# A change to a kernel

A Trainium2 kernel in raw Bass. Each change is traced through the code before it is run; then its result is given, and at the end why.

## The inputs

From the reference program:

~~~python
D_MODEL = 1024
BATCH = 1
SEQ = 1024
DEPTH = 2
DEC_BATCH = 8
DEC_SEQ = 8
PAST_LEN = 8192
PAGE_SIZE = 128
N_EVEN = (DEPTH + 1) // 2
N_ODD = DEPTH // 2
HEAD_DIM = 64
SB_HEADS = 8
SB_WIDTH = SB_HEADS * HEAD_DIM
SB_BLOCK = 128
SSM_WIDTH = D_MODEL // 2
SSM_GROUP = 16
SSM_GROUPS = SSM_WIDTH // SSM_GROUP
SSM_STATE = 64
DIL_PATTERNS = ((128, 1), (512, 4), (2048, 16))
DIL_HEADS = 4
DIL_WIDTH = DIL_HEADS * HEAD_DIM
DIL_BLOCK = 128
ML_HEADS = 4
ML_HEAD_DIM = 128
ML_WIDTH = ML_HEADS * ML_HEAD_DIM
ML_CHUNK = 64
D_FF = 4 * D_MODEL
ROPE_THETA = 10000.0
LN_EPS = 1e-5
DN_ALPHA = (2 * DEPTH) ** 0.25
DN_BETA = (8 * DEPTH) ** -0.25
EVEN_IN = 3 * SB_WIDTH + SSM_WIDTH
EVEN_OUT = SB_WIDTH + SSM_WIDTH
ODD_IN = 3 * len(DIL_PATTERNS) * DIL_WIDTH + 4 * ML_WIDTH + 2 * ML_HEADS
ODD_OUT = DIL_WIDTH + ML_WIDTH
kernel_name = "hybrid_sb_s5_dilated_mlstm_step"
~~~

The reference program's inputs, by name, type and shape:

~~~text
x_prompt: float32 [1, 1024, 1024]
x_sample: float32 [8, 8, 1024]
cache_sb_kv: float32 [1, 640, 128, 2, 8, 64]
state_ssm: float32 [1, 8, 2, 32, 64]
cache_dil0_kv: float32 [1, 8, 128, 2, 4, 64]
cache_dil1_kv: float32 [1, 8, 512, 2, 4, 64]
cache_dil2_kv: float32 [1, 8, 2048, 2, 4, 64]
state_mlstm_c: float32 [1, 8, 4, 128, 128]
state_mlstm_n: float32 [1, 8, 4, 128]
state_mlstm_m: float32 [1, 8, 4]
page_table: int32 [8, 64]
w_in_even: float32 [1, 1024, 2048]
w_out_even: float32 [1, 1024, 1024]
sb_bias: float32 [1, 8]
ssm_lambda_re: float32 [1, 32, 64]
ssm_lambda_im: float32 [1, 32, 64]
ssm_log_dt: float32 [1, 32]
ssm_b_re: float32 [1, 32, 64, 16]
ssm_b_im: float32 [1, 32, 64, 16]
ssm_c_re: float32 [1, 32, 16, 64]
ssm_c_im: float32 [1, 32, 16, 64]
ssm_d: float32 [1, 32, 16]
ssm_w_glu: float32 [1, 512, 512]
w_in_odd: float32 [1, 1024, 4360]
w_out_odd: float32 [1, 768, 1024]
mlstm_b_if: float32 [1, 2, 4]
ln_mix_g: float32 [2, 1024]
ln_mix_b: float32 [2, 1024]
ln_ffn_g: float32 [2, 1024]
ln_ffn_b: float32 [2, 1024]
ffn_w1: float32 [2, 1024, 4096]
ffn_w2: float32 [2, 4096, 1024]
~~~

## The kernel

This version passes the check below. Parts that the changes do not touch are left out, as marked.

~~~python
from contextlib import ExitStack
import numpy as np
import concourse.bass as bass
import concourse.mybir as mybir
F32 = mybir.dt.float32
I32 = mybir.dt.int32
F32R = mybir.dt.float32r
ALU = mybir.AluOpType
ACT = mybir.ActivationFunctionType
AX = mybir.AxisListType
P = 128
SEQ = 1024
DB, DS = 8, 8
NSMP = DB * DS
NT = SEQ + NSMP
D = 1024
KD = D // P
TT = 9
NTP = TT * P
# ... lines 20 to 23 left out
SBH, HD = 8, 64
PAGE, NPAGES = 128, 64
# ... lines 26 to 31 left out
class Kernel:
    def __init__(self, nc, io, ctx):
        self.nc, self.io, self.ctx = nc, io, ctx
        self.ident = ctx.enter_context(nc.sbuf_tensor("ident", [P, P], F32))
        self.eps = ctx.enter_context(nc.sbuf_tensor("eps", [P, 1], F32))
        self.sems, self.late = [], []
# ... lines 38 to 42 left out
    def new_xT(self, name, ctx):
        self.xT_at = next_left(self.nc)
        self.xT = ctx.enter_context(self.nc.sbuf_tensor(name, [P, KD, NT], F32))
    def high_xT(self, name):
        return self.nc.alloc_sbuf_tensor_at(name, [P, KD, NT], F32R, offset=self.xT_at)
    def sem(self, name):
        self.sems.append(self.nc.alloc_semaphore(name))
        return self.sems[-1]
    def late_sem(self, name, value):
        sem = self.nc.alloc_semaphore(name)
# ... lines 53 to 65 left out
    def __init__(self, K, name, shape, source, side="right", at=None):
        self.K, self.source, self.ctx = K, source, ExitStack()
# ... lines 68 to 83 left out
    def __init__(self, eng, sem, base=0):
        self.eng, self.sem, self.n, self.base = eng, sem, 0, base
# ... lines 86 to 89 left out
HALF = 256
# ... lines 91 to 93 left out
def turn_and_project(K, T, xH, xL, qT_at, uT_at, I, space):
    nc, io = K.nc, K.io
    w_in = io["w_in_even"][0].rearrange("(k p) n -> p k n", p=P)
    RING, PIECES, NB = 4, 4, 6
    PK = KD // PIECES
    with ExitStack() as ctx:
        sb = lambda name, shape, dt=F32: ctx.enter_context(nc.sbuf_tensor("pe_" + name, shape, dt))
        at = lambda name, offset, dt: nc.alloc_sbuf_tensor_at("pe_" + name, [P, KD, HALF], dt, offset=offset)
# ... lines 102 to 178 left out
        with nc.Block() as block:
            @block.sync
            def _(sp):
# ... lines 182 to 189 left out
                def store(t, kind):
# ... lines 191 to 193 left out
                    if kind == "v":
                        for s in range(2):
                            which, n = nth[(s, "v", t, 0, HALF)]
                            sp.wait_ge(copied[which], n)
                        sp.dma_start(rows[:, 1, :], T["v"][0:r, t, :]).then_inc(v_stored, 16)
                    else:
                        which, n = nth[(3, "kn", t, 0, 512)]
# ... lines 201 to 227 left out
            def _(g):
                g.memset(pad[:, :], 0.0).then_inc(padded, 1)
                g.wait_ge(padded, 1)
                for part in (xH, xL):
                    g.tensor_copy(part[:, :, NT:], pad[:, :].unsqueeze(1).to_broadcast([P, KD, NTP - NT])).then_inc(padded, 1)
# ... lines 233 to 243 left out
            def _(pe):
# ... lines 245 to 254 left out
                for i, u in enumerate(units):
# ... lines 256 to 262 left out
                    if i >= NB:
                        pe.wait_ge(copied[i % 2], (i - NB) // 2 + 1)
                    if kind == "kn":
                        r = rows_of(f)
                        if f == 0:
                            for which in range(2):
                                pe.wait_ge(copied[which], max(n for w, n in k_units if w == which))
                        for c in range(4):
                            mm = pe.transpose(banks[i % NB][0:r, c * P:(c + 1) * P], T["kT"][:, c, f * P:f * P + r], K.ident[:, :])
                    else:
                        for k in range(KD):
# ... lines 274 to 278 left out
                            for n, (p, q) in enumerate(((0, 0), (0, 1), (1, 0))):
                                mm = pe.matmul(banks[i % NB][:, 0:nn], a[p], b[q], start=(k == 0 and n == 0), stop=(k == KD - 1 and n == 2))
                    mm.then_inc(done, 1)
STEPS = NPAGES // 2
ROWS = SBH * DS
HW = SBH * HD
QUAD = 32
# ... lines 286 to 288 left out
PAIRS = P // 2
def row_blocks():
    return [(c, b, QUAD * c + 2 * DS * b, ROWS * b + 2 * DS * c) for c in range(4) for b in range(2)]
FACTOR_STEP = 10
class SampleInputs:
    def __init__(self, K, ctx):
        self.K = K
        sb = lambda name, shape, dt=F32: ctx.enter_context(K.nc.sbuf_tensor("si_" + name, shape, dt, side="right"))
# ... lines 297 to 306 left out
    def load(self, sp):
        io = self.K.io
        sp.dma_start(self.table[:, :], io["page_table"].rearrange("b n -> (b n)").rearrange("(a n) -> a n", a=1)).then_inc(self.table_loaded, 16)
        for c, b, at, src in row_blocks():
            for hh in range(2):
                p = at + DS * hh
                sp.dma_start(self.bias[p:p + DS, :], io["sb_bias"][0, 2 * c + hh:2 * c + hh + 1].partition_broadcast(DS)).then_inc(self.loaded, 16)
            sp.dma_start(self.mask[at:at + 2 * DS, :, :, :], io["c_smask"][:, src:src + 2 * DS].rearrange("m p a k -> p m a k")).then_inc(self.loaded, 16)
        sp.wait_ge(self.cleared, 2)
        for c, b, at, src in row_blocks():
# ... lines 317 to 328 left out
PIECE = 3
AHEAD = 2
def prompt_blocks():
    blocks = []
    for c in range(SBH // 2):
# ... lines 334 to 342 left out
def stick_both(K, T, I, factors):
    nc, io = K.nc, K.io
    blocks = prompt_blocks()
    NB, NU, CH = len(blocks), 2 * len(blocks), PIECE * P
    with ExitStack() as ctx:
        sb = lambda name, shape, dt=F32: ctx.enter_context(nc.sbuf_tensor("ss_" + name, shape, dt))
        more = sb("kv", [P, LOOSE, 4, 2 * HW])
        I.kv = [K.x[:, 0:4, :], K.x[:, 4:8, :]] + [more[:, i] for i in range(LOOSE)]
        kv, kv_loaded, bias, mask, hmask, sel = I.kv, I.kv_loaded, I.bias, I.mask, I.hmask, I.sel
        kT = sb("kT", [P, 4, 2, 2, PAIRS, 2])
# ... lines 353 to 364 stand in the diff
        ob = ctx.enter_context(nc.psum_tensor("ss_ob", [P, 512], F32))
        zp = [ctx.enter_context(nc.psum_tensor(f"ss_zp{hh}", [P, 512], F32)) for hh in range(2)]
        to = ctx.enter_context(nc.psum_tensor("ss_to", [P, 512], F32))
        op = to[:, CH:CH + P]
        S = {n: K.sem("ss_" + n) for n in (
# ... lines 370 to 389 stand in the diff
                    I.pages(sp, g)
            @block.tensor
            def _(pe):
                def turn_keys(g, j):
# ... lines 394 to 398 left out
                    for c in range(4):
                        mm = pe.transpose(turn_b[m % 3][:, c, :], kv[g % SLOTS][:, j, c * P:(c + 1) * P], K.ident[:, :])
                    mm.then_inc(S["k_turned"], 1)
# ... lines 402 to 407 stand in the diff
                        for c in range(4):
                            lo = QUAD * c
                            mm = pe.matmul(zb[lo:lo + QUAD, :], qbd[:, 2 * (g // STEPS) + b, c, :],
# ... lines 411 to 417 stand in the diff
                def values(g):
                    s = g % STEPS
                    pe.wait_ge(S["wT_ready"], g + 1)
                    if s == 0 and g == 0:
                        pe.wait_ge(S["newacc"], 1)
                    elif s == 0:
                        pe.wait_ge(S["om"], g // STEPS)
                    for r in range(2):
                        for b in range(2):
                            for c in range(4):
                                lo = QUAD * c
                                mm = pe.matmul(ob[lo:lo + QUAD, b * P:(b + 1) * P], wT[:, r * P + lo:r * P + lo + QUAD],
# ... lines 430 to 433 left out
                def gather(i):
                    pe.wait_ge(S["om"], i + 1)
                    flat = sel[:, :, :].rearrange("p a b -> p (a b)")
                    for n, part in enumerate((om[:, 0, :], om[:, 1, :], newacc[:, i, :])):
                        mm = pe.matmul(wb[:, 0:8 * DS], part, flat, start=(n == 0), stop=(n == 2))
                    mm.then_inc(S["sel"], 1)
                def prompt_scores(k):
                    c, qb, b0, b1 = blocks[k]
                    n = (b1 - b0) * P
                    if k >= 1:
                        pe.wait_ge(p_read, 2 * k)
# ... lines 445 to 460 stand in the diff
                        mm = pe.transpose(to[:, n:n + P], pz[:, u % 2, n:n + P], K.ident[:, :])
                    mm.then_inc(p_turned, 1)
# ... lines 463 to 469 stand in the diff
                        for hh in range(2):
                            lo, h = HD * hh, 2 * c + hh
# ... lines 472 to 479 stand in the diff
                    for b in range(2):
                        for c in range(4):
                            lo = QUAD * c
# ... lines 483 to 499 stand in the diff
                    t = tick(g)
                    if g < NSTEP:
                        turn_keys(g, 0)
                        turn_keys(g, 1)
                    if t - 2 < NU:
# ... lines 505 to 509 left out
                        turn_weights(g - 1)
                    if t % 2 == 0 and t // 2 < NB:
# ... lines 512 to 523 stand in the diff
                step = Chain(v, S["dve"])
                flat = lambda t: t.rearrange("p a b -> p (a b)")
                def copy_keys(g, j):
                    v.wait_ge(S["k_turned"], 4 * g + j + 1)
                    if g >= 1:
                        v.wait_ge(S["logits"], g)
                    v.tensor_copy(kT[:, :, j // 2, :, :, j % 2],
# ... lines 531 to 546 stand in the diff
                        v.wait_ge(S["sel"], i)
                    v.tensor_tensor(om[:, :, :], ob[:, 0:2 * P].rearrange("p (a b) -> p a b", a=2), hmask[:, :, :], ALU.mult).then_inc(S["om"], 1)
                def keep_outputs(i):
                    v.wait_ge(S["sel"], i + 1)
                    v.tensor_copy(K.xT[:, 0:4, SEQ + i * (2 * DS):SEQ + (i + 1) * (2 * DS)],
                                  wb[:, 0:8 * DS].rearrange("p (a b) -> p a b", a=4)).then_inc(S["out"], 1)
                def prompt_left(u):
# ... lines 554 to 571 stand in the diff
                    v.wait_ge(p_out, k + 1)
                    if first(k):
                        v.tensor_copy(home, op).then_inc(p_kept, 1)
                    else:
# ... lines 576 to 606 stand in the diff
                    step(v.tensor_tensor_scan(ln_[:, bp, 1:NSMP][:, ::-1], ln_[:, bp, 1:NSMP][:, ::-1],
                                              none[:, 0:1].to_broadcast([P, NSMP - 1]), 1.0, ALU.mult, ALU.add))
# ... lines 609 to 633 stand in the diff
                        next(space, None)
                    if t < NU:
                        prompt_left(t)
                    if t % 2 == 1 and 0 <= (t - 5) // 2 < NB:
                        prompt_keep((t - 5) // 2)
                assert next(space, "over") == "over"
                take_outputs(DB // 2 - 1)
# ... lines 641 to 667 stand in the diff
            def _(a):
                flat = lambda t: t.rearrange("p a b -> p (a b)")
                def copy_keys(g, j):
                    a.wait_ge(S["k_turned"], 4 * g + j + 1)
                    if g >= 1:
                        a.wait_ge(S["logits"], g)
                    a.activation(kT[:, :, j // 2, :, :, j % 2],
                                 turn_b[(4 * g + j) % 3][:, :, :].rearrange("p c (q a) -> p c a q", a=2), ACT.Copy).then_inc(k_copied[0], 1)
# ... lines 676 to 685 stand in the diff
                    if g >= 1:
                        a.wait_ge(S["pv_done"], g)
                    a.activation(wT[:, :], wb, ACT.Copy).then_inc(S["wT_ready"], 1)
                def prompt_kept(u):
                    n, h = width(u), 2 * blocks[u // 2][0] + u % 2
                    a.wait_ge(p_logits, u // 2 + 1)
                    if u >= 3:
                        a.wait_ge(p_weights, u - 2)
                    a.activation(pl[:, u % 3, CH - n:CH], zp[u % 2][:, 0:n], ACT.Sigmoid, bias=pless[:, h:h + 1], scale=-HD ** -0.5).then_inc(p_left, 1)
                def prompt_share(u):
                    n, h = width(u), 2 * blocks[u // 2][0] + u % 2
                    if u >= 2:
                        a.wait_ge(p_turned, u - 1)
                    a.activation(pz[:, u % 2, 0:n], zp[u % 2][:, 0:n], ACT.Sigmoid, bias=pbias[:, h:h + 1], scale=HD ** -0.5).then_inc(p_read, 1)
                def prompt_copy(u):
                    k, n = u // 2, width(u)
                    a.wait_ge(p_turned, u + 1)
                    if k >= 2:
                        a.wait_ge(p_out, k - 1)
                    a.activation(pwT[:, u % 4, 0:n], to[:, 0:n], ACT.Copy).then_inc(p_copied[0], 1)
                a.activation(K.xT[:, 1, :], T["qT"][:, 1, :], ACT.Copy).then_inc(moved[0], 1)
                a.activation(K.xT[:, 3, :], T["qT"][:, 3, :], ACT.Copy).then_inc(moved[0], 1)
# ... lines 708 to 714 stand in the diff
                a.activation(flat(ln_[:, :, :]), flat(zn[:, :, :]), ACT.Sigmoid, bias=less[:, :], scale=-HD ** -0.5).then_inc(S["nkept"], 1)
                a.wait_ge(S["nkept"], 1)
                a.activation(flat(zn[:, :, :]), flat(zn[:, :, :]), ACT.Sigmoid, bias=bias[:, :], scale=HD ** -0.5).then_inc(S["nsh"], 1)
# ... lines 718 to 721 left out
                for g in range(NSTEP + 1):
# ... lines 723 to 726 left out
                        next(space)
                    if g < NSTEP:
                        copy_keys(g, 0)
# ... lines 730 to 736 stand in the diff
                        prompt_share(t)
SG, SC, SS = 32, 16, 64
SJ = SG * SS // P
# ... lines 740 to 751 left out
class SpaceInputs:
    def __init__(self, K, ctx):
        self.K = K
        sb = lambda name, shape: ctx.enter_context(K.nc.sbuf_tensor("s5i_" + name, shape, F32, side="right"))
        self.lam, self.ldt, self.ssm_d = sb("lam", [P, 2, SJ]), sb("ldt", [P, SJ]), sb("d", [P, 4])
        self.bn = sb("bn", [P, 2, SJ, SC])
        self.loaded = K.nc.alloc_semaphore("s5i_ld")
    LOADS = 7
    def load(self, sp):
        io, ld = self.K.io, self.loaded
        flat = lambda n: io[n][0].rearrange("g p -> (g p)").rearrange("(j p) -> p j", p=P)
        with self.K.nc.allow_non_contiguous_dma(reason="small"):
            sp.dma_start(self.lam[:, 0, :], flat("ssm_lambda_re"), allow_slow_non_contiguous=True).then_inc(ld, 16)
            sp.dma_start(self.lam[:, 1, :], flat("ssm_lambda_im"), allow_slow_non_contiguous=True).then_inc(ld, 16)
            for half in range(2):
                src = io["ssm_log_dt"][0].rearrange("(j a) -> a j", a=2)[half]
                sp.dma_start(self.ldt[half * SS:(half + 1) * SS, :], src.partition_broadcast(SS), allow_slow_non_contiguous=True).then_inc(ld, 16)
            for r, n in enumerate(("ssm_b_re", "ssm_b_im")):
                sp.dma_start(self.bn[:, r], io[n][0].rearrange("(j a) p c -> (a p) j c", a=2)).then_inc(ld, 16)
            sp.dma_start(self.ssm_d[:, :], io["ssm_d"][0].rearrange("(q g) c -> (g c) q", q=4), allow_slow_non_contiguous=True).then_inc(ld, 16)
class SpaceFactors:
    def __init__(self, K, I, ctx):
        self.K, self.I = K, I
        sb = lambda name, shape: ctx.enter_context(K.nc.sbuf_tensor("s5f_" + name, shape, F32))
        self.cf, self.pw = sb("cf", [P, 24, SJ]), sb("pw", [P, 2, LC + 1, SJ])
        self.bb, self.tmpb = sb("bb", [P, 2, SJ, SC]), sb("tmpb", [P, SJ, SC])
        self.E = K.xT[:, 4:8, :].rearrange("p a b -> p (a b)")[:, 0:2 * SJ * NCH].rearrange("p (r j k) -> p r j k", r=2, j=SJ)
        self.m8 = self.cf[:, 3, :]
        self.dt_set, self.lrdt_set, self.mag_set, self.red_set, self.trig_set, self.own = (
            K.sem("s5f_" + n) for n in ("dt", "lrdt", "mag", "red", "trig", "own"))
# ... lines 782 to 797 left out
    def vector(self, v):
        (dt, lrdt, mag, m8, den, rden, am1, t0, t1, t2, gr, gi, th, n_, red, ab, sn, cs_) = self.parts()
        lr, li, own = self.I.lam[:, 0, :], self.I.lam[:, 1, :], self.own
# ... lines 801 to 803 left out
        step = Chain(v, own)
        tt = lambda o, x, y, op: step(v.tensor_tensor(o, x, y, op))
        ts = lambda o, x, s1, s2, o1, o2=None: step(v.tensor_scalar(o, x, s1, s2, o1, o2) if o2 is not None else v.tensor_scalar(o, x, s1, None, o1))
        def beside(ins):
            ins.then_inc(own, 1)
# ... lines 809 to 892 left out
def state_space(K, T, I, F):
    nc, io = K.nc, K.io
    uT = T["uT"]
    K.sems.append(I.loaded)
    with ExitStack() as ctx:
        sb = lambda name, shape, dt=F32: ctx.enter_context(nc.sbuf_tensor("s5_" + name, shape, dt))
# ... lines 899 to 925 left out
        S = {n: K.sem("s5_" + n) for n in ("h0ld", "cld", "padz", "kz", "caz", "own", "wr", "wi",
                                           "cturn", "cS", "hturn", "h0", "wturn", "bT", "kd", "KT", "xd", "xc", "cat", "ca",
                                           "tapped", "rin", "pin", "scan", "pback", "Hset", "Hn", "yd", "yc", "lastr", "fin", "fturn", "osem", "sto")}
        pw, bb, m8, E = F.pw, F.bb, F.m8, F.E
        halves = [(SS * a, slice(SC * a, SC * a + SC)) for a in range(2)]
        with nc.Block() as block:
# ... lines 932 to 994 left out
            def _(v):
                own = S["own"]
# ... lines 997 to 1190 left out
def gate_and_project(K, T, ahead):
    nc, io = K.nc, K.io
    GATES = [(0, 1), (1, 2), (3, 3), (6, 2)]
    NG = len(GATES)
    with ExitStack() as ctx:
        sb = lambda name, shape: ctx.enter_context(nc.sbuf_tensor("gp_" + name, shape, F32))
# ... lines 1197 to 1203 left out
        with nc.Block() as block:
# ... lines 1205 to 1209 left out
            def _(v):
# ... lines 1211 to 1215 left out
                def weigh(s):
                    v.wait_ge(sig, s + 1)
                    v.tensor_tensor(y[:, :, tokens(s)], uT[:, :, tokens(s)], sq[:, :, tokens(s)], ALU.mult).then_inc(gelu, 1)
# ... lines 1219 to 1254 left out
def project_and_norm(K, tag, weights, kt, residual, gain, bias, high_part, low, ahead, given=None, high_w=None):
    nc, io = K.nc, K.io
    LAG = 2
    with ExitStack() as ctx:
        sb = lambda name, shape: ctx.enter_context(nc.sbuf_tensor(f"{tag}_{name}", shape, F32))
# ... lines 1260 to 1271 left out
        with nc.Block() as block:
# ... lines 1273 to 1289 left out
            def _(pe):
# ... lines 1291 to 1322 left out
                def early(u):
# ... lines 1324 to 1444 left out
KF = FC // P
# ... lines 1446 to 1455 left out
def feed_forward(K, tag, layer, xH, xL, first_w1, gain, bias, rows, ahead=None):
    nc, io = K.nc, K.io
# ... lines 1458 to 1460 left out
    flat = lambda ap: ap.rearrange("p a b -> p (a b)")
    HSLOTS = 3
    with ExitStack() as ctx:
        sb = lambda name, shape, dt=F32: ctx.enter_context(nc.sbuf_tensor(f"{tag}_{name}", shape, dt))
# ... lines 1465 to 1477 left out
        hh, hl = sb("hh", [P, 2, KF, NTP], F32R), sb("hl", [P, 2, KF, SEQ], F32R)
# ... lines 1479 to 1505 left out
        first = lambda i, c: isinstance(i, int) and i == 0 and c == 0
# ... lines 1507 to 1786 left out
WINDOWS = ((128, 1), (512, 4), (2048, 16))
# ... lines 1788 to 1796 left out
    r, at = t * P // (SEQ // step), t * P % (SEQ // step)
    return slice(at * step + r, (at + P - 1) * step + r + 1, step)
def dilated_project(K, G, g, weights, ahead):
    nc, io = K.nc, K.io
# ... lines 1801 to 1804 left out
    with ExitStack() as ctx:
        sb = lambda name, shape: ctx.enter_context(nc.sbuf_tensor(tag + name, shape, F32))
# ... lines 1807 to 1816 left out
        ld, qk_done, v_done, products, rotated, v_copied, turned, copied, v_stored, q_kept = (
            K.sem(tag + n) for n in ("ld", "qk", "v", "ab", "rot", "vc", "trn", "cp", "vs", "qkp"))
# ... lines 1819 to 1823 left out
        def stores(t):
            if t == TT - 1:
                return [(slice(0, NSMP), out_s[:, :, :])]
            first = SEQ - min(window, SEQ)
# ... lines 1828 to 1952 left out
def dilated_both(K, G, g, weights, ahead):
    nc, io = K.nc, K.io
# ... lines 1955 to 1959 left out
    NTL = SEQ // P
    before = [tile_tokens(g - 1, t).start >= tile_step(g - 1) for t in range(NTL)]
    with ExitStack() as ctx:
        sb = lambda name, shape: ctx.enter_context(nc.sbuf_tensor(tag + name, shape, F32))
# ... lines 1964 to 1977 left out
        ld, qk_done, v_done, products, rotated, v_copied, turned, copied, v_stored, q_kept = (
            K.sem(tag + n) for n in ("ld", "qk", "v", "ab", "rot", "vc", "trn", "cp", "vs", "qkp"))
        mask_ld, logits, z_ready, m_ready, exps, probs, lse_ready, w_turned, pT_ready, out_done, o_copied, l_turned, l_copied, dv, lg = (
# ... lines 1981 to 1987 left out
        def stores(t):
            if t == TT - 1:
                return [(slice(0, NSMP), out_s[:, :, :])]
            first = SEQ - min(window, SEQ)
# ... lines 1992 to 2230 left out
        mm = pe.matmul(bank[:, 0:nn], w[:, k, at:at + P], xT[:, k, n0:n0 + nn], start=(k == 0), stop=(k == KD - 1))
    return mm
DECAYED = 3 + 1 + 3 + 1 + 2 + 3
def last_prompt_and_rows(K, G, weights, next_weights, first_keys):
    nc, io = K.nc, K.io
    tag, g = "dl_", 2
    qkT, vd, oT, lseT = G["qkT"][g % 2], G["vd"][g % 2], G["oT"][g], G["lseT"][g]
    NTL, ZN = SEQ // P, 3
# ... lines 2239 to 2242 left out
    with ExitStack() as ctx:
        sb = lambda name, shape: ctx.enter_context(nc.sbuf_tensor(tag + name, shape, F32))
# ... lines 2245 to 2251 left out
        mask_ld, logits, z_ready, m_ready, exps, probs, lse_ready, w_turned, pT_ready, out_done, o_copied, l_turned, l_copied, own, lg = (
            K.sem(tag + n) for n in ("mld", "lgt", "z", "m", "e", "p", "lse", "t", "pT", "o", "oc", "lt", "lc", "dv", "lg"))
        at = [K.x_at]
# ... lines 2255 to 2260 left out
        gs, before, end_m, ends, one, m_out, wo = (row(n, [MH, NSMP]) for n in ("gs", "bf", "em", "ends", "one", "mo", "wo"))
        R = row("R", [P, NT])
        ld, pe_s, dv, ac, st, zeroed = (K.sem("mr_" + n) for n in ("ld", "pe", "dv", "ac", "st", "zero"))
# ... lines 2264 to 2504 left out
def dilated_combine(K, tag, oT, lse, cT, slices, beside=None):
    nc, io = K.nc, K.io
    ntok = cT.shape[2]
    with ExitStack() as ctx:
        sb = lambda name, shape: ctx.enter_context(nc.sbuf_tensor(tag + name, shape, F32))
# ... lines 2510 to 2512 left out
        ld, dv, e_, wr, br, us, centred, summed, logs, normed = (
            K.sem(tag + n) for n in ("ld", "dv", "e", "wr", "br", "us", "cen", "sum", "log", "nrm"))
        units = [(pair, n0, nn) for n0, nn in slices for pair in range(2)]
        NS, tokens = len(slices), lambda s: slice(slices[s][0], slices[s][0] + slices[s][1])
        if beside:
            mkT, first_keys, w_keys, w_next = beside
            key_b = [ctx.enter_context(nc.psum_tensor(f"{tag}k{i}", [P, 512], F32)) for i in range(2)]
            keys_done, keys_kept, moved = (K.sem(tag + n) for n in ("kd", "kk", "mv"))
# ... lines 2521 to 2612 left out
MH, MD = 4, 128
# ... lines 2614 to 2617 left out
MSLAB = 256
def mlstm_project(K, G, first_slab):
    nc, io = K.nc, K.io
# ... lines 2621 to 2639 left out
    early = min(i for i, u in enumerate(units) if u[1] == "kn")
    keys_done = max(i for i, u in enumerate(units) if u[1] == "k") + 1
    NB = 4
# ... lines 2643 to 2652 left out
        sb = lambda name, shape: ctx.enter_context(nc.sbuf_tensor("mp_" + name, shape, F32))
# ... lines 2654 to 2683 left out
        q_out, mask_ld, mult, red, pv = (K.sem("mp_" + n) for n in ("qo", "mk", "mu", "red", "pv"))
# ... lines 2685 to 2985 left out
def mlstm_states(K, G, ahead):
    nc, io = K.nc, K.io
    mqT, mkT, kn, ve, og, Mrow, cols, wold = (G[n] for n in ("mqT", "mkT", "kn", "ve", "og", "Mrow", "cols", "wold"))
    units = [(c, h) for c in range(NCK) for h in range(MH)]
    NU = len(units)
    W, L, RING = MD + 1, TT - 1, 4
    STEPS = NU + 5
    PER = NU // MH
    GROUPS = [(0, 3), (3, 6), (6, 8)]
# ... lines 2995 to 2998 left out
        sb = lambda name, shape: ctx.enter_context(nc.sbuf_tensor("mc_" + name, shape, F32))
# ... lines 3000 to 3021 left out
        ld, sc, ex, er, pr, nd, hr, ht, hc, kwr, ud, cu, dv, fin, c_done, c0 = (
            K.sem("mc_" + n) for n in ("ld", "sc", "ex", "er", "pr", "nd", "hr", "ht", "hc", "kw", "ud", "cu", "dv", "fin", "cd", "c0"))
        sto = K.late_sem("mc_sto", 48)
        n_scaled, masked, dil_kept, m_ld = K.sem("mc_nsc"), K.sem("mc_masked"), K.sem("mc_dk"), [K.sem(f"mc_m{c}") for c in range(RING)]
        s_ld, tin, cin, s_sc, ms_, s_ex, s_pr, s_nd, ur, s_hr, s_ht, s_hc, pre, to, co, s_sto, nin, kr, pd = (
            K.sem("ms_" + n) for n in ("ld", "tin", "cin", "sc", "ms", "ex", "pr", "nd", "ur", "hr", "ht", "hc", "pre",
                                       "to", "co", "sto", "nin", "kr", "pd"))
# ... lines 3029 to 3354 left out
def program(nc, io):
    with ExitStack() as ctx:
        K = Kernel(nc, io, ctx)
        with ExitStack() as even:
# ... lines 3359 to 3363 left out
            with ExitStack() as attn:
                T = {"uT": uT}
                T["kT"] = attn.enter_context(nc.sbuf_tensor("kT", [P, 4, NT], F32, side="right"))
                T["v"] = attn.enter_context(nc.sbuf_tensor("v_sb", [P, TT, 512], F32, side="right"))
                with ExitStack() as split:
                    T["qT"] = split.enter_context(nc.sbuf_tensor("qT", [P, 4, NT], F32, side="right"))
# ... lines 3370 to 3388 left out
            with nc.sbuf_tensor("po0_wh1", [P, 4, D], F32R) as second:
# ... lines 3390 to 3393 left out
        weights = group_weights(K, 0, K.x_at)
# ... lines 3395 to 3405 left out
        kept, kept_at = ctx.enter_context(ExitStack()), next_left(nc)
# ... lines 3407 to 3480 left out
        self.high = self.ctx.enter_context(K.nc.sbuf_tensor(f"w1h_{layer}", [P, KD, FC], F32R, side="left"))
        self.low_at = next_left(K.nc)
        self.low = self.ctx.enter_context(K.nc.sbuf_tensor(f"w1l_{layer}", [P, KD, FC], F32R, side="left"))
        self.high_set, self.low_set, self.early = K.sem(f"w1h_{layer}"), K.sem(f"w1l_{layer}"), K.sem(f"w1e_{layer}")
# ... lines 3485 to 3498 left out
def group_weights(K, g, at=None):
# ... lines 3500 to 3538 left out
    own = [j <= i, (j <= i) & ((i - j) % (WINDOWS[2][1] // tile_step(2)) == 0)]
# ... lines 3540 to 3566 left out
    arrays, io = {}, {}
# ... lines 3568 to 3570 left out
        io[name] = nc.dram_tensor(f"in_{name}", a.shape, _mybir.dt.from_np(a.dtype), kind="ExternalInput").ap()
    for name, a in constants().items():
        arrays[name] = a
        io[name] = nc.dram_tensor(name, a.shape, _mybir.dt.from_np(a.dtype), kind="ExternalInput").ap()
    for name, shape in _OUTS:
        io[name] = nc.dram_tensor(f"out_{name}", shape, _mybir.dt.float32, kind="ExternalOutput").ap()
# ... lines 3577 to 3579 left out
~~~

## The check

Each version is built for the chip and then run in the instruction-level simulator with its race detector on. The run must end, and the outputs must be finite and agree with the reference within bounds. A version can fail by a data race, a semaphore race, a deadlock, NaN or inf, wrong values, a read of memory that it has not written, or a refusal by the build. The simulator fills memory that was never written with NaN and refuses most reads of bytes that still belong to an earlier tile. The race detector takes semaphore waits and drains, with what follows from them, as order. Queue order serves between TensorE's matmuls and transposes, except in the row-tile case below; on another engine it does not order a compute instruction's write after an earlier compute instruction's read, whatever the distance. It also counts as data races, when nothing orders them, two engines on one PSUM bank and 32-partition quadrant, reads included; two matmuls from different row tiles of one tiling mode into one bank and quadrant; and two Pool instructions in which different Q7 cores both read or both write the same 16 partitions, the cores being counted from each operand's start partition. A wait on an engine's compute instruction covers its earlier compute instructions. Most reads of SBUF or PSUM bytes last written under another tensor's name are refused, padding included.

## Change 1, to the kernel above

~~~diff
--- before.py
+++ after.py
@@ -353,12 +353,14 @@
         z, l, left = sb("z", [P, 2 * PAGE]), sb("l", [P, 2 * PAGE + 1]), sb("left", [P, 2, 2 * PAGE + 1])
         w, wT = sb("w", [P, 2, PAIRS, 2]), sb("wT", [P, 2 * PAGE])
         qbd = sb("qbd", [P, DB, 4, QUAD])
-        hide, pbias, pless = sb("hide", [P, P]), sb("pbias", [P, SBH]), sb("pless", [P, SBH])
+        hidden, seen = sb("hidden", [P, CH]), sb("seen", [P, CH])
+        pbias, pless = sb("pbias", [P, SBH]), sb("pless", [P, SBH])
         less, none, carry0 = sb("less", [P, 1]), sb("none", [P, 1]), sb("carry0", [P, 4])
-        zn, ln_, wnT = sb("zn", [P, 4, NSMP]), sb("ln", [P, 4, NSMP]), sb("wnT", [NSMP, 4, P])
+        zn, ln_ = sb("zn", [P, 4, NSMP]), sb("ln", [P, 4, NSMP])
         newacc, om = sb("newacc", [P, 4, P]), sb("om", [P, 2, P])
         pair = om[:, 0, :]
         pwT, pl, pz = sb("pwT", [P, 4, CH]), sb("pl", [P, 3, CH + 1]), sb("pz", [P, 2, CH])
+        wnT = pwT[0:NSMP, 2:4, :].rearrange("p a b -> p (a b)")[:, 0:4 * P].rearrange("p (a b) -> p a b", a=4)
         turn_b = [ctx.enter_context(nc.psum_tensor(f"ss_tk{i}", [P, 4, P], F32)) for i in range(3)]
         zw = ctx.enter_context(nc.psum_tensor("ss_zw", [P, 512], F32))
         zb, wb = zw[:, 0:2 * PAGE], zw[:, 2 * PAGE:4 * PAGE]
@@ -370,20 +372,22 @@
             "set", "qbd", "zn", "dve", "wn", "wnt", "wntc", "pvn", "newacc", "k_turned", "logits",
             "share", "kept", "summed", "weights", "w_turned", "wT_ready", "pv_done", "om", "sel", "out", "znc", "nkept", "nsh")}
         k_copied = [K.sem("ss_kca"), K.sem("ss_kcv")]
-        p_loaded, p_logits, p_left, p_read, p_summed, p_carried, p_weights, p_turned, p_out, p_kept, p_set = (
-            K.sem("sp_" + n) for n in ("ld", "lg", "left", "read", "sum", "car", "w", "trn", "out", "kept", "set"))
+        p_loaded, p_logits, p_left, p_read, p_summed, p_carried, p_weights, p_turned, p_out, p_kept, p_set, p_seen, p_masks = (
+            K.sem("sp_" + n) for n in ("ld", "lg", "left", "read", "sum", "car", "w", "trn", "out", "kept", "set", "seen", "masks"))
         p_copied = [K.sem("sp_tca"), K.sem("sp_tcv")]
         moved = [K.sem("sp_mva"), K.sem("sp_mvv")]
-        QBD = 1 + 16
+        QBD = 1 + 4
         END = STEPS - 1
         width = lambda u: P * (blocks[u // 2][3] - blocks[u // 2][2])
         first = lambda k: blocks[k][3] == blocks[k][1] + 1
         tick = lambda g: g + AHEAD
+        copier = lambda u: int(first(u // 2))
+        copies = lambda which, u: sum(copier(n) == which for n in range(u + 1))
         with nc.Block() as block:
             @block.sync
             def _(sp):
                 sp.dma_start(pbias[:, :], io["sb_bias"][0].partition_broadcast(P)).then_inc(p_loaded, 16)
-                sp.dma_start(hide[:, :], io["c_strict_neg"]).then_inc(p_loaded, 16)
+                sp.dma_start(hidden[:, CH - P:CH], io["c_strict"]).then_inc(p_loaded, 16)
                 for g in range(NSTEP):
                     if g >= SLOTS:
                         sp.wait_ge(S["pv_done"], g - SLOTS + 1)
@@ -402,6 +406,8 @@
                 def scores(g):
                     for which in range(2):
                         pe.wait_ge(k_copied[which], 2 * g + 2)
+                    if g == 0:
+                        pe.wait_ge(S["znc"], 1)
                     if g >= STEPS and g % STEPS == 1:
                         pe.wait_ge(S["out"], g // STEPS)
                     for b in range(2):
@@ -411,7 +417,7 @@
                                            kT[:, c, b, :, :, :], start=(b == 0), stop=(b == 1))
                     mm.then_inc(S["logits"], 1)
                 def turn_weights(g):
-                    pe.wait_ge(S["weights"], 2 * (g + 1))
+                    pe.wait_ge(S["weights"], g + 1)
                     for r in range(2):
                         mm = pe.transpose(wb[:, r * P:(r + 1) * P], w[:, r, :, :].rearrange("p q a -> p (q a)"), K.ident[:, :])
                     mm.then_inc(S["w_turned"], 1)
@@ -445,16 +451,15 @@
                     for hh in range(2):
                         lo = HD * hh
                         mm = pe.matmul(zp[hh][:, 0:n], K.xT[lo:lo + HD, c, qb * P:(qb + 1) * P],
-                                       T["kT"][lo:lo + HD, c, b0 * P:b1 * P], start=True, stop=not first(k))
-                    if first(k):
-                        for hh in range(2):
-                            mm = pe.matmul(zp[hh][:, n - P:n], K.ident[:, :], hide[:, :], start=False, stop=True)
+                                       T["kT"][lo:lo + HD, c, b0 * P:b1 * P], start=True, stop=True)
                     mm.then_inc(p_logits, 1)
                 def prompt_turn(u):
                     k = u // 2
                     pe.wait_ge(p_weights, u + 1)
+                    if u == 0:
+                        pe.wait_ge(p_masks, 1)
                     if u >= 1:
-                        pe.wait_ge(p_copied[(u - 1) % 2], (u - 1) // 2 + 1)
+                        pe.wait_ge(p_copied[copier(u - 1)], copies(copier(u - 1), u - 1))
                     if k >= 2:
                         pe.wait_ge(p_kept, k - 1)
                     for n in range(0, width(u), P):
@@ -463,7 +468,7 @@
                 def prompt_values(k):
                     c, qb, b0, b1 = blocks[k]
                     for which in range(2):
-                        pe.wait_ge(p_copied[which], min(k + 2, NB))
+                        pe.wait_ge(p_copied[which], copies(which, min(2 * k + 3, NU - 1)))
                     if k >= 1:
                         pe.wait_ge(p_kept, k)
                     for i in range(b1 - b0):
@@ -472,8 +477,20 @@
                             mm = pe.matmul(op[lo:lo + HD, :], T["v"][:, b0 + i, h * HD:(h + 1) * HD],
                                            pwT[:, (2 * k + hh) % 4, i * P:(i + 1) * P], start=(i == 0), stop=(i == b1 - b0 - 1))
                     mm.then_inc(p_out, 1)
+                def turn_new():
+                    pe.wait_ge(S["wn"], 1)
+                    for bp in range(4):
+                        mm = pe.transpose(ob[0:NSMP, bp * P:(bp + 1) * P], zn[:, bp, :], K.ident[:, :])
+                    mm.then_inc(S["wnt"], 1)
+                def values_new():
+                    pe.wait_ge(S["wntc"], 1)
+                    for bp in range(4):
+                        for c in range(4):
+                            lo = QUAD * c
+                            mm = pe.matmul(ob[lo:lo + QUAD, bp * P:(bp + 1) * P], wnT[:, bp, lo:lo + QUAD],
+                                           T["v"][0:NSMP, TT - 1, c * P:(c + 1) * P], start=True, stop=True)
+                    mm.then_inc(S["pvn"], 1)
                 pe.wait_ge(moved[1], 1)
-                pe.wait_ge(p_loaded, 32)
                 prompt_scores(0)
                 pe.wait_ge(S["qbd"], QBD)
                 for bp in range(4):
@@ -483,17 +500,8 @@
                             mm = pe.matmul(zb[lo:lo + QUAD, bp * NSMP:(bp + 1) * NSMP], qbd[:, 2 * bp + b, c, :],
                                            T["kT"][:, c, SEQ:NT], start=(b == 0), stop=(b == 1))
                 mm.then_inc(S["zn"], 1)
-                pe.wait_ge(S["wn"], 1)
-                for bp in range(4):
-                    mm = pe.transpose(to[0:NSMP, bp * P:(bp + 1) * P], zn[:, bp, :], K.ident[:, :])
-                mm.then_inc(S["wnt"], 1)
-                pe.wait_ge(S["wntc"], 1)
-                for bp in range(4):
-                    for c in range(4):
-                        lo = QUAD * c
-                        mm = pe.matmul(ob[lo:lo + QUAD, bp * P:(bp + 1) * P], wnT[:, bp, lo:lo + QUAD],
-                                       T["v"][0:NSMP, TT - 1, c * P:(c + 1) * P], start=True, stop=True)
-                mm.then_inc(S["pvn"], 1)
+                pe.wait_ge(p_loaded, 32)
+                pe.transpose(to[:, 0:P], hidden[:, CH - P:CH], K.ident[:, :]).then_inc(p_seen, 1)
                 pe.wait_ge(moved[0], 2)
                 pe.wait_ge(moved[1], 2)
                 for g in range(NSTEP + 1):
@@ -512,12 +520,16 @@
                         prompt_scores(t // 2)
                     if t % 2 == 1 and 0 <= (t - 5) // 2 < NB:
                         prompt_values((t - 5) // 2)
+                    if g == 0:
+                        turn_new()
                     if g >= 1:
                         values(g - 1)
                     if g > STEPS and g < NSTEP and g % STEPS == 1:
                         gather(g // STEPS - 1)
                     if g < NSTEP:
                         scores(g)
+                    if g == 0:
+                        values_new()
                 gather(DB // 2 - 1)
             @block.vector
             def _(v):
@@ -531,16 +543,16 @@
                                   turn_b[(4 * g + j) % 3][:, :, :].rearrange("p c (q a) -> p c a q", a=2)).then_inc(k_copied[1], 1)
                 def left_before(g):
                     v.wait_ge(S["kept"], g + 1)
-                    if g >= 2:
-                        v.wait_ge(S["weights"], 2 * (g - 1))
                     before = left[:, (g - 1) % 2, 0:1] if g % STEPS else carry0[:, g // STEPS:g // STEPS + 1]
-                    late, early = slice(PAGE, 2 * PAGE + 1), slice(0, PAGE)
-                    v.tensor_tensor_scan(left[:, g % 2, late][:, ::-1], l[:, late][:, ::-1], none[:, 0:1].to_broadcast([P, PAGE + 1]),
+                    v.tensor_tensor_scan(left[:, g % 2, ::-1], l[:, ::-1], none[:, 0:1].to_broadcast([P, 2 * PAGE + 1]),
                                          before, ALU.mult, ALU.add).then_inc(S["summed"], 1)
-                    v.wait_ge(S["summed"], 2 * g + 1)
-                    v.tensor_tensor_scan(left[:, g % 2, early][:, ::-1], l[:, early][:, ::-1], none[:, 0:1].to_broadcast([P, PAGE]),
-                                         left[:, g % 2, PAGE:PAGE + 1], ALU.mult, ALU.add).then_inc(S["summed"], 1)
-                    v.wait_ge(S["summed"], 2 * g + 2)
+                    v.wait_ge(S["summed"], g + 1)
+                def weigh(g):
+                    v.wait_ge(S["share"], g + 1)
+                    if g >= 1:
+                        v.wait_ge(S["w_turned"], g)
+                    v.tensor_tensor(w[:, :, :, :], z[:, :].rearrange("p (a q r) -> p r q a", a=2, r=2),
+                                    left[:, g % 2, 1:2 * PAGE + 1].rearrange("p (a q r) -> p r q a", a=2, r=2), ALU.mult).then_inc(S["weights"], 1)
                 def take_outputs(i):
                     v.wait_ge(S["pv_done"], STEPS * (i + 1))
                     if i >= 1:
@@ -554,18 +566,18 @@
                     n, i = width(u), u % 3
                     v.wait_ge(p_left, u + 1)
                     own = pl[:, i, CH - n:CH][:, ::-1]
-                    before = 1.0 if first(u // 2) else pl[:, i, CH:CH + 1]
-                    v.tensor_tensor_scan(own, own, none[:, 0:1].to_broadcast([P, n]), before, ALU.mult, ALU.add).then_inc(p_summed, 1)
-                    v.wait_ge(p_summed, u + 1)
-                    if u >= 1:
-                        v.wait_ge(p_weights, u)
-                    v.tensor_copy(pl[:, (u + 2) % 3, CH:CH + 1], pl[:, i, CH - n:CH - n + 1]).then_inc(p_carried, 1)
+                    if first(u // 2):
+                        v.tensor_tensor_scan(own, own, hidden[:, CH - n:CH][:, ::-1], 1.0, ALU.mult, ALU.max).then_inc(p_summed, 1)
+                    else:
+                        v.wait_ge(p_carried, u - 1)
+                        v.tensor_tensor_scan(own, own, none[:, 0:1].to_broadcast([P, n]), pl[:, i, CH:CH + 1],
+                                             ALU.mult, ALU.add).then_inc(p_summed, 1)
                 def prompt_copy(u):
                     k, n = u // 2, width(u)
                     v.wait_ge(p_turned, u + 1)
                     if k >= 2:
                         v.wait_ge(p_out, k - 1)
-                    v.tensor_copy(pwT[:, u % 4, 0:n], to[:, 0:n]).then_inc(p_copied[1], 1)
+                    v.tensor_tensor(pwT[:, u % 4, 0:n], to[:, 0:n], seen[:, CH - n:CH], ALU.mult).then_inc(p_copied[1], 1)
                 def prompt_keep(k):
                     c, qb, b0, b1 = blocks[k]
                     home = K.xT[:, c, qb * P:(qb + 1) * P]
@@ -576,31 +588,34 @@
                         v.wait_ge(p_kept, k)
                         v.tensor_tensor(home, home, op, ALU.add).then_inc(p_kept, 1)
                 v.tensor_copy(K.xT[:, 0, :], T["qT"][:, 0, :]).then_inc(moved[1], 1)
-                v.memset(qbd[:, :, :, :].rearrange("p a b c -> p (a b c)"), 0.0).then_inc(S["qbd"], 1)
                 v.wait_ge(S["qbd"], 1)
-                for c in range(4):
-                    for hh in range(2):
-                        lo = HD * hh
-                        for b in range(2):
-                            at = 2 * DS * b + DS * hh
-                            v.tensor_copy(qbd[lo:lo + HD, b::2, c, at:at + DS],
-                                          T["qT"][lo:lo + HD, c, SEQ:NT].rearrange("p (b s) -> p b s", b=DB)[:, b::2, :]).then_inc(S["qbd"], 1)
-                v.tensor_copy(K.xT[:, 2, :], T["qT"][:, 2, :]).then_inc(moved[1], 1)
+                for hh in range(2):
+                    lo = HD * hh
+                    for b in range(2):
+                        at = 2 * DS * b + DS * hh
+                        v.tensor_copy(qbd[lo:lo + HD, b::2, :, at:at + DS],
+                                      T["qT"][lo:lo + HD, :, SEQ:NT].rearrange("p c (b s) -> p b c s", b=DB)[:, b::2, :, :]).then_inc(S["qbd"], 1)
                 v.memset(none[:, :], 0.0).then_inc(S["set"], 1)
                 v.memset(l[:, 2 * PAGE:2 * PAGE + 1], 1.0).then_inc(S["set"], 1)
                 v.wait_ge(p_loaded, 32)
                 v.tensor_scalar(pless[:, :], pbias[:, :], -1.0, None, ALU.mult).then_inc(p_set, 1)
                 v.wait_ge(I.loaded, 16 * I.LOADS)
                 v.tensor_scalar(less[:, :], bias[:, :], -1.0, None, ALU.mult).then_inc(S["set"], 1)
+                v.tensor_copy(K.xT[:, 2, :], T["qT"][:, 2, :]).then_inc(moved[1], 1)
+                v.memset(hidden[:, 0:CH - P], 0.0).then_inc(p_set, 1)
+                v.memset(seen[:, 0:CH - P], 1.0).then_inc(p_set, 1)
                 v.wait_ge(moved[0], 2)
                 v.wait_ge(moved[1], 2)
-                v.wait_ge(S["qbd"], QBD)
                 v.memset(pl[:, :, CH:CH + 1], 1.0).then_inc(p_set, 1)
                 v.wait_ge(S["zn"], 1)
                 v.tensor_tensor(flat(zn[:, :, :]), zb, flat(mask[:, 1]), ALU.add).then_inc(S["znc"], 1)
                 step(v.tensor_tensor(pair, hmask[:, 0, :], hmask[:, 1, :], ALU.add))
-                v.wait_ge(S["set"], 2)
-                v.wait_ge(p_set, 2)
+                v.wait_ge(p_seen, 1)
+                v.tensor_copy(seen[:, CH - P:CH], to[:, 0:P]).then_inc(p_masks, 1)
+                v.tensor_scalar(hidden[:, CH - P:CH], hidden[:, CH - P:CH], -1.0, 1.0, ALU.mult, ALU.add).then_inc(p_masks, 1)
+                v.wait_ge(p_masks, 2)
+                v.wait_ge(S["set"], 3)
+                v.wait_ge(p_set, 4)
                 prompt_left(0)
                 v.wait_ge(S["nkept"], 1)
                 for bp in range(4):
@@ -609,25 +624,28 @@
                 step(v.tensor_tensor(carry0[:, :], ln_[:, :, 0], ln_[:, :, 1], ALU.mult))
                 v.wait_ge(S["nsh"], 1)
                 v.tensor_tensor(zn[:, :, 0:NSMP - 1], zn[:, :, 0:NSMP - 1], ln_[:, :, 1:NSMP], ALU.mult).then_inc(S["wn"], 1)
-                v.wait_ge(S["wnt"], 1)
-                v.tensor_copy(flat(wnT[:, :, :]), to[0:NSMP, :]).then_inc(S["wntc"], 1)
                 prompt_left(1)
-                v.wait_ge(S["pvn"], 1)
-                v.tensor_tensor(newacc[:, :, :], ob[:, :].rearrange("p (a b) -> p a b", a=4),
-                                pair.unsqueeze(1).to_broadcast([P, 4, P]), ALU.mult).then_inc(S["newacc"], 1)
                 space = factors.vector(v)
                 for g in range(NSTEP + 1):
                     t = tick(g)
                     if g >= 1:
                         left_before(g - 1)
+                        weigh(g - 1)
+                    if g == 1:
+                        v.wait_ge(S["pvn"], 1)
+                        v.tensor_tensor(newacc[:, :, :], ob[:, :].rearrange("p (a b) -> p a b", a=4),
+                                        pair.unsqueeze(1).to_broadcast([P, 4, P]), ALU.mult).then_inc(S["newacc"], 1)
                     if g > STEPS and g < NSTEP and g % STEPS == 1:
                         take_outputs(g // STEPS - 1)
                     if g < NSTEP:
                         copy_keys(g, 1)
-                    if t % 2 == 1 and t - 2 < NU:
+                    if t - 2 < NU and copier(t - 2) == 1:
                         prompt_copy(t - 2)
                     if g < NSTEP:
                         copy_keys(g, 3)
+                    if g == 0:
+                        v.wait_ge(S["wnt"], 1)
+                        v.tensor_copy(flat(wnT), ob[0:NSMP, :]).then_inc(S["wntc"], 1)
                     if g > STEPS and g < NSTEP and g % STEPS == 1:
                         keep_outputs(g // STEPS - 1)
                     if g >= FACTOR_STEP:
@@ -641,27 +659,22 @@
                 keep_outputs(DB // 2 - 1)
             @block.gpsimd
             def _(p):
-                def weigh(g, a):
-                    p.wait_ge(S["summed"], 2 * g + 2 - a)
-                    if a == 1:
-                        p.wait_ge(S["share"], g + 1)
-                        if g >= 1:
-                            p.wait_ge(S["w_turned"], g)
-                    at = PAGE * a
-                    p.tensor_tensor(w[:, :, :, a], z[:, at:at + PAGE].rearrange("p (q r) -> p r q", r=2),
-                                    left[:, g % 2, at + 1:at + PAGE + 1].rearrange("p (q r) -> p r q", r=2), ALU.mult).then_inc(S["weights"], 1)
                 def prompt_weigh(u):
                     n = width(u)
+                    p.wait_ge(p_summed, u + 1)
+                    if u >= 1:
+                        p.wait_ge(p_weights, u)
+                    p.tensor_copy(pl[:, (u + 2) % 3, CH:CH + 1], pl[:, u % 3, CH - n:CH - n + 1]).then_inc(p_carried, 1)
                     p.wait_ge(p_read, u + 1)
-                    p.wait_ge(p_carried, u + 1)
                     own = pz[:, u % 2, 0:n]
                     p.tensor_tensor(own, own, pl[:, u % 3, CH - n + 1:CH + 1], ALU.mult).then_inc(p_weights, 1)
+                p.memset(qbd[:, :, :, :].rearrange("p a b c -> p (a b c)"), 0.0).then_inc(S["qbd"], 1)
+                p.wait_ge(p_set, 4)
                 prompt_weigh(0)
                 for g in range(NSTEP + 1):
                     t = tick(g)
                     if g >= 1:
-                        weigh(g - 1, 1)
-                        weigh(g - 1, 0)
+                        p.wait_ge(S["weights"], g)
                     if t - 1 < NU:
                         prompt_weigh(t - 1)
             @block.scalar
@@ -676,10 +689,10 @@
                 def shares(g):
                     a.wait_ge(S["logits"], g + 1)
                     if g >= 1:
-                        a.wait_ge(S["summed"], 2 * g)
+                        a.wait_ge(S["summed"], g)
                     a.activation(l[:, 0:2 * PAGE], zb, ACT.Sigmoid, bias=less[:, :], scale=-HD ** -0.5).then_inc(S["kept"], 1)
                     if g >= 1:
-                        a.wait_ge(S["weights"], 2 * g)
+                        a.wait_ge(S["weights"], g)
                     a.activation(z[:, :], zb, ACT.Sigmoid, bias=bias[:, :], scale=HD ** -0.5).then_inc(S["share"], 1)
                 def copy_weights(g):
                     a.wait_ge(S["w_turned"], g + 1)
@@ -708,7 +721,7 @@
                 a.wait_ge(moved[1], 2)
                 a.wait_ge(S["qbd"], QBD)
                 a.wait_ge(p_loaded, 32)
-                a.wait_ge(p_set, 2)
+                a.wait_ge(p_set, 1)
                 prompt_kept(0)
                 a.wait_ge(S["set"], 3)
                 a.wait_ge(S["znc"], 1)
@@ -730,7 +743,7 @@
                         copy_keys(g, 2)
                     if g >= 1:
                         copy_weights(g - 1)
-                    if t % 2 == 0 and t - 2 < NU:
+                    if t - 2 < NU and copier(t - 2) == 0:
                         prompt_copy(t - 2)
                     if t < NU:
                         prompt_kept(t)
~~~

### Trace

1. The hunks, in order.
- Buffers: `hide` becomes `hidden`, `seen` [P, 384]; `wnT` becomes a view of `pwT[0:64, 2:4]`.
- Semaphores: `p_seen`, `p_masks` added; `QBD` = 5; `copier`, `copies`; `c_strict` is loaded into `hidden[:, 256:384]`.
- PE: `scores(0)` waits `znc`; `turn_weights` waits `weights` g+1; the mask matmul goes; `prompt_turn` and `prompt_values` count by `copies`; `turn_new`, `values_new` use bank `ob` at g=0; `hidden` is transposed into `to`.
- DVE: one scan per step, `weigh` moved in, masked scan, masked copy, `qbd` copies merged, mask set-up, `newacc` moved to g=1, `wnT` copy at g=0.
- Pool: `weigh` removed, carry copy and `qbd` memset added.
- ACT: counts halved, `p_set` 1, `copier` test.

2. Names and space. `io["c_strict"]` needs an entry in `constants()`; those lines are left out. `hidden` and `seen` add 2×1536 bytes; `hide` (512) and `wnT` (2048) go: net +512 bytes per partition.

3. `hidden`, `seen`. Is each byte written before use, and is the in-place flip ordered after the transpose? PE waits `p_loaded` 32, transposes, increments `p_seen`. DVE waits `p_seen` 1 before copying `to[:, 0:P]` and before flipping `hidden`. DVE then waits `p_masks` 2 and `p_set` 4 (pless, two memsets, `pl` memset: four increments). `prompt_turn(0)` overwrites `to` after `p_masks` 1, the first DVE increment, which is the copy out of `to`. ACT's `p_set` 1 is the `pless` write, the only one it reads. Closed.

4. Bank `zw`. DVE reads `zb` and increments `znc`. PE no longer waits `wn` before the loop. At g=0 `turn_new` waits `wn` 1, a later DVE instruction, and `scores(0)` waits `znc` too. `turn_weights(0)` follows. `shares(g)` reads `zb`; `weigh(g)` waits `share` g+1; `turn_weights(g)` waits `weights` g+1, so the `wb` write follows both ACT reads.

5. Bank `ob`. Chain: `turn_new` → `wnt` → DVE copy → `wntc` → `values_new` → `pvn` → `newacc` read → `values(0)` waits `newacc` 1. Each access to the bank is semaphore-ordered. `pair` aliases `om[:, 0]`; `take_outputs(0)` at g=33 waits `pv_done` 32, which follows `values(0)`, which follows `newacc`. Ordered.

6. Deadlock at g=0 and g=1? DVE at g=0 (t=2): `copy_keys(0,1)`, `prompt_copy(0)` if block 0 is first, `copy_keys(0,3)`, wait `wnt`. PE reaches `turn_new` after the key turns, `prompt_turn(0)` and `prompt_scores(1)`, which waits `p_read` 2. Both ACT shares for u=0,1 must precede the loop since t starts at 2; those lines are left out and unchanged. `wn` is raised before the DVE loop. `scores(0)` needs `copy_keys(0,3)`, which precedes the `wnt` wait. At g=1 DVE runs `left_before(0)`, `weigh(0)`, then waits `pvn`; PE issued `values_new` at the end of g=0. `values(0)` waits `newacc` with nothing circular.

7. `wnT` in `pwT` slots 2 and 3. Could `prompt_copy(2)` overwrite slot 2 while `values_new` reads it? `prompt_copy(2)` runs at t=4, g=2, and waits `p_turned` 3. `prompt_turn(2)` is issued in PE's g=2, after `values_new` in g=0, and a wait on an engine's compute instruction covers its earlier compute instructions. The DVE write of `wnT` is covered through `wntc` → PE → `p_turned`, also for an ACT copier. The tensor name stays `pwT`; 512 of 768 columns are used. Closed by `p_turned`.

8. `copies`. Each semaphore is incremented by one engine, in u order, so `copies(which, u)` is the exact count after unit u. `prompt_values(k)` runs at t=2k+5, needing units to 2k+3, copied at t=2k+5. The copy of 2k+3 needs `p_turned` 2k+4, issued earlier in the same PE trip. On DVE the copy precedes `prompt_keep(k)` in the trip. This wait also keeps the `op` write off bank `to` while the copier reads it. The next copy, 2k+4, against `prompt_keep(k)` reading `op` in the same bank from another engine: `prompt_turn(2k+4)` has index k+2 and waits `p_kept` k+1. Last block: `min(2k+3, NU-1)` caps it. A zero count passes at once.

9. `left`, `w`, `z`, `l`. The wait on `weights` in `left_before` is removed. `left[:, g%2]` was read by `weigh(g-2)` on DVE; is the overwrite ordered? `left_before(g)` waits `kept` g+1, from `shares(g)`, issued after `shares(g-1)` waited `weights` g-1, which is `weigh(g-2)`. Ordered through ACT. The same slot's column 0 was read by `left_before(g-1)`, waited via `summed` g. `weigh` reads `left` after `summed` g+1, and writes `w` after `w_turned` g. `l` and `z` rewrites wait `summed` g and `weights` g. The rearrange "p (a q r) -> p r q a" matches `w[:, r, q, a]` with column a·128+2q+r, as the two Pool forms did. The single scan runs from column 256 (value 1.0) down to 0, the same product as the split pair.

10. `pl` carries, now on Pool. `prompt_weigh(u)` copies from slot u%3 into `pl[:, (u+2)%3, CH]`. Readers of that column: the multiply of u-1 (waited, `p_weights` u) and the scan of u-1 (covered by `p_summed` u+1). The previous writer, carry u-3, is covered by the same `p_weights` wait. The scan of u waits `p_carried` u-1, the carry from u-2. The multiply of u reads the column written by carry u-2, covered by `p_weights` u. For a first block this column is garbage-free but not 1.0; it meets only the last key of the diagonal block, masked by `seen` afterwards, and the old mask zeroed it likewise. The copy and the multiply of one u are adjacent Pool reads of `pl`, both from partition 0, so core k reads its own 16 partitions in each. ACT overwrites slot u%3 after `p_weights` u-2, the multiply of u-3, which covers its carry copy. The dropped `p_carried` wait is thus not needed. u=0 follows `p_set` 4.

11. Pool's loop wait `weights` g precedes `prompt_weigh(g+1)`; `weigh(g-1)` opens DVE's trip g and needs nothing from that Pool call. `prompt_left(t)` waits carry t-2 from Pool's trip g-1, whose waits are `weights` g-1, `p_summed` t-1, `p_read` t-1, all from earlier trips. No cycle.

12. Values. With `c_strict` as 1 where key < query, `hidden` becomes 1 on masked keys. The scan gives max(state·kept, 1) = 1 there and max(state·kept, 0) elsewhere, the same products as a −inf logit gave. `seen` is the transpose, applied to the [key, query] layout of `to`; columns 256:384 align with the diagonal block, last in the width n. The orientation of `c_strict` lies in the lines left out. Unmasked logits pass through a sigmoid and stay finite.

13. `qbd`. Pool memset gives 1, DVE waits 1, four copies give 5; shapes [64, 4, 4, 8] agree. No other increments can reach 5 early. DVE's wait for `QBD` is dropped; `v.wait_ge(moved[1], 2)` still covers the four copies, which DVE issues before its second `moved[1]` copy, and `v.wait_ge(S["zn"], 1)` follows PE's wait on `QBD`. Removing the mask matmul leaves `zp[0]`, `zp[1]` written by separate row tiles into separate banks; the `p_logits` increment sits on the last.

14. No fault follows from the printed lines. The riskiest new access is the overwrite of `pwT` slot 2 under `wnT`, closed by `wait_ge(p_turned, u + 1)`; next is the `left` rewrite, closed through `kept`. The residual risks are the unseen `c_strict` and a missed ordering. The forecast is a pass.

Verdict before the run: it passes the check (chance of passing: 70 in 100).

### Result

The version passed the check. It also gave the right result on a Trainium2 chip.

## Why change 1 passed

A near version failed with a data race:

~~~text
RaceCondition: Single-core race (core 0)
WRITE(ss_pl) without proper synchronization with prior op READ(ss_pl) which is Pool instruction #11, but this WRITE is only synchronized with Pool instructions through #8.
Prior Instruction I-19786 :  PL TensorTensor wait:S[sp_read]>=1 out=[dt.float32@ss_pz_set:[[768, 128], [1, 384]]] in=[dt.float32@ss_pz_set:[[768, 128], [1, 384]], dt.float32@ss_pl_set+1:[[1155, 128], [1, 384]]] op=AluOpType.mult  update:S[sp_w]++1
Current Instruction I-19788 :  PL TensorCopy wait:S[sp_sum]>=2 out=[dt.float32@ss_pl_set+384:[[1155, 128], [1, 1]]] in=[dt.float32@ss_pl_set+385:[[1155, 128], [1, 1]]]  update:S[sp_car]++1
~~~

From that version to this one:

~~~diff
--- before.py
+++ after.py
@@ -663,4 +663,6 @@
                     n = width(u)
                     p.wait_ge(p_summed, u + 1)
+                    if u >= 1:
+                        p.wait_ge(p_weights, u)
                     p.tensor_copy(pl[:, (u + 2) % 3, CH:CH + 1], pl[:, u % 3, CH - n:CH - n + 1]).then_inc(p_carried, 1)
                     p.wait_ge(p_read, u + 1)
~~~

The tightest place is the carry column `pl[:, i, CH]`, whose copy the change moves from VectorE into Pool's `prompt_weigh`. The multiply of unit u-1 reads `pl[:, (u-1) % 3, CH - n + 1:CH + 1]`, which ends on column 384. The next Pool instruction, the copy of unit u, writes `pl[:, (u + 2) % 3, CH:CH + 1]`, the same slot and column.

The message shows this pair. I-19786 (`sp_read>=1`, unit 0) reads 384 elements from offset 1, so offsets 1 to 384. I-19788 (`sp_sum>=2`, unit 1) writes offset 384, slot (1+2)%3 = 0. Its only wait, `p_summed`, comes from VectorE's scan of unit 1, which does not follow Pool's multiply of unit 0.

The deciding rule is the check's own: outside TensorE, queue order does not order a compute instruction's write after an earlier compute instruction's read. `p.wait_ge(p_weights, u)` supplies the order, since the multiply of u-1 is the u-th increment of `p_weights`. The kernel before the change had the same guard on VectorE, `v.wait_ge(p_weights, u)`; it had to move with the copy.

Whether the near version gives wrong values on a chip is not run. Both accesses start at partition 0.

The trace in hindsight. The forecast was right. Step 10 decided it: it named the multiply of u-1 as reader and `p_weights` u as its guard, the pair in the near version's message. Step 14 ranked `pwT` and `left` as riskiest and omitted `pl`.

Step 10, "not 1.0": for units 0 and 1 the column still holds the memset's 1.0. Step 11, "`weigh(g-1)` opens DVE's trip g": `left_before(g-1)` opens it. Step 11's list of Pool waits omits `p_weights` t-2.

Steps 2 and 12 (`c_strict`), 6 (early shares) and 7 (`prompt_turn(2)` at g=2) rested on left-out lines. The pass settles that `c_strict` exists with the right orientation and that no cycle forms.

To carry over. When an instruction moves onto the engine that also reads its destination, check that its write-after-read wait moves with it: on Pool, following the reader in the queue does not order the write for the race detector. Work out the ring slot and column of the previous unit's read to find the needed count.
